# A change to a kernel

A Trainium2 kernel in Tile. Each change is traced through the code before it is run; then its result is given, and at the end why.

## The inputs

From the reference program:

~~~python
D_MODEL = 1024
BATCH = 1
SEQ = 512
DEPTH = 2
GRID_W = 64
CTX_LEN = 256
ROPE_BASE = 10000.0
LN_EPS = 1e-6
RMS_EPS = 1e-6
RET_HEADS = 4
RET_HEAD_DIM = 128
RET_WIDTH = RET_HEADS * RET_HEAD_DIM
RET_CHUNK = 128
MLA_HEADS = 4
MLA_Q_RANK = 384
MLA_KV_RANK = 256
MLA_NOPE = 128
MLA_ROPE = 64
MLA_V = 128
MLA_WIDTH = MLA_HEADS * MLA_V
ATTN_BLOCK = 128
LRU_WIDTH = 512
LRU_BLOCKS = 8
LRU_BLOCK = LRU_WIDTH // LRU_BLOCKS
LRU_C = 8.0
LRU_CONV = 4
SSD_HEADS = 8
SSD_HEAD_DIM = 64
SSD_WIDTH = SSD_HEADS * SSD_HEAD_DIM
SSD_GROUPS = 2
SSD_STATE = 128
SSD_CONV = 4
SSD_CHUNK = 128
SSD_XBC = SSD_WIDTH + 2 * SSD_GROUPS * SSD_STATE
N_BRANCH = 4
BRANCH_WIDTH = 512
D_FF = 2816
FFN_CONV = 3
DEEPNORM_ALPHA = (2 * DEPTH) ** 0.25
DEEPNORM_BETA = (8 * DEPTH) ** -0.25
IN_SPLITS = (N_BRANCH * D_MODEL, RET_WIDTH, RET_WIDTH, RET_WIDTH, RET_WIDTH, MLA_Q_RANK, MLA_KV_RANK, MLA_ROPE, LRU_WIDTH, LRU_WIDTH, SSD_WIDTH, SSD_XBC, 2 * SSD_HEADS)
IN_WIDTH = sum(IN_SPLITS)
~~~

The reference program's inputs, by name, type and shape:

~~~text
x: float32 [1, 512, 1024]
c: float32 [1, 1024]
ctx: float32 [1, 256, 1024]
c_ctx: float32 [1024]
ada_w: float32 [2, 1024, 6144]
ada_b: float32 [2, 6144]
w_in: float32 [2, 1024, 9424]
ret_decay: float32 [2, 2, 4]
ret_gn_w: float32 [2, 512]
ret_gn_b: float32 [2, 512]
mla_q_norm: float32 [2, 384]
mla_w_uq: float32 [2, 384, 768]
mla_kv_norm: float32 [2, 256]
mla_w_ukv: float32 [2, 256, 1024]
lru_conv_w: float32 [2, 4, 512]
lru_conv_b: float32 [2, 512]
lru_gate_w: float32 [2, 2, 2, 8, 64, 64]
lru_gate_b: float32 [2, 2, 2, 512]
lru_lambda: float32 [2, 2, 512]
ssd_conv_w: float32 [2, 4, 1024]
ssd_conv_b: float32 [2, 1024]
ssd_dt_bias: float32 [2, 2, 8]
ssd_a_log: float32 [2, 2, 8]
ssd_d: float32 [2, 8]
ssd_norm_w: float32 [2, 512]
w_branch: float32 [2, 4, 512, 1024]
w_out: float32 [2, 1024, 1024]
ln1_w: float32 [2, 1024]
ln1_b: float32 [2, 1024]
ffn_w_up: float32 [2, 1024, 5632]
ffn_conv_w: float32 [2, 3, 5632]
ffn_conv_b: float32 [2, 5632]
ffn_w_down: float32 [2, 2816, 1024]
ln2_w: float32 [2, 1024]
ln2_b: float32 [2, 1024]
~~~

## The kernel

This version passes the check below. Parts that the changes do not touch are left out, as marked.

~~~python
import numpy as np
import concourse.bass as bass
import concourse.tile as tile
from concourse import mybir
F32 = mybir.dt.float32
F32R = mybir.dt.float32r
AF = mybir.ActivationFunctionType
ALU = mybir.AluOpType
AX = mybir.AxisListType
PSUM = bass.MemoryType.PSUM
DRAM = bass.MemoryType.DRAM
P = 128
D = 1024
DEPTH = 2
SEQ = 512
CTX = 256
T = CTX + SEQ
NT = T // P
D_FF = 2816
NF = D_FF // P
LN_EPS = 1e-6
RMS_EPS = 1e-6
ALPHA = (2 * DEPTH) ** 0.25
RET_SCALE = 128 ** -0.5
MLA_SCALE = 192 ** -0.5
GELU_C = (2.0 / np.pi) ** 0.5
SEG_C = (0, CTX)
SEG_L = (CTX, SEQ)
N_SLOT = 32
N_SLOT_FF = 22
N_HALF = 14
_CO = {}
_n = 0
for _name, _w in (("ident", 128), ("cosr", 256), ("sinr", 256), ("cosm", 128), ("sinm", 128), ("posf", 128), ("posb", 128), ("mu", 128), ("ml", 128), ("rowf", 128), ("rowb", 128), ("col", 2), ("sel", 2)):
    _CO[_name] = (_n, _w)
    _n += _w
NCONST = _n
_PO = {}
_n = 0
for _name, _w in (("gn_w", 4), ("gn_b", 4), ("qn", 3), ("kvn", 2), ("lcw", 16), ("lcb", 4), ("lgb", 16), ("lam", 8), ("scw", 32), ("scb", 8), ("snw", 4), ("fcw", 132), ("fcb", 44)):
    _PO[_name] = (_n, _w)
    _n += _w
NPV = _n
NPR = 48
TCOPT = dict(schedule_with_timeline_sim=True)
def MARK(nc, name):
    pass
def trunk(tc, xin, cc, const, pv, pr, rows, ada_b, ada_w, w_in, w_uq, w_ukv, w_lg, w_br, w_out, w_up, w_dn, out):
    nc = tc.nc
    uid = [0]
    def nm(p):
        uid[0] += 1
        return f"{p}{uid[0]}"
    from contextlib import ExitStack
    with ExitStack() as ctx:
        E = ctx.enter_context
        cp = E(tc.tile_pool(name="cp", bufs=1))
        lp = E(tc.tile_pool(name="lp", bufs=1))
        sm = E(tc.tile_pool(name="sm", bufs=4))
        tp = E(tc.tile_pool(name="tp", bufs=4))
        wp = E(tc.tile_pool(name="wp", bufs=3))
        hp = E(tc.tile_pool(name="hp", bufs=16))
        cur = []
        dp = E(tc.tile_pool(name="dp", bufs=1, space=DRAM))
        pg = E(tc.tile_pool(name="pg", bufs=4, space=PSUM))
        pc = E(tc.tile_pool(name="pc", bufs=4, space=PSUM))
        act, dve, pool, pe, sy = nc.scalar, nc.vector, nc.gpsimd, nc.tensor, nc.sync
        def S(dt=F32, w=T):
            return cur[-1].tile([P, w], dt, tag="q" if w == 512 and len(cur) == 2 else "s", name=nm("s"), **({"bufs": N_HALF} if w == 512 and len(cur) == 2 else {}))
        def G():
            return pg.tile([P, 512], F32, tag="g", name=nm("g"))
        def C():
            return pc.tile([P, 512], F32, tag="c", name=nm("c"))
        def small(n, tag="sm", dt=F32):
            return sm.tile([P, n], dt, tag=tag, name=nm(tag))
        def T256(dt=F32, tag="t"):
            return tp.tile([P, 256], dt, tag=tag, name=nm("t"), bufs=3 if tag == "t" else 4)
        def tt(o, a, b, op):
            dve.tensor_tensor(out=o, in0=a, in1=b, op=op)
        def ts(o, a, s1, op0, s2=None, op1=None):
            if s2 is None:
                dve.tensor_scalar(out=o, in0=a, scalar1=s1, scalar2=None, op0=op0)
            else:
                dve.tensor_scalar(out=o, in0=a, scalar1=s1, scalar2=s2, op0=op0, op1=op1)
        def stt(o, a, s, b, op0, op1):
            dve.scalar_tensor_tensor(out=o, in0=a, scalar=s, in1=b, op0=op0, op1=op1)
        MUL, ADD, SUB, MAX, MIN = ALU.mult, ALU.add, ALU.subtract, ALU.max, ALU.min
        cst = cp.tile([P, NCONST], F32, name="cst")
        sy.dma_start(out=cst, in_=const)
        def K(name):
            o, w = _CO[name]
            return cst[:, o:o + w]
        ident = K("ident")
        cosr = K("cosr").rearrange("p (a o b) -> p a o b", a=4, o=1)
        sinr = K("sinr").rearrange("p (a o b) -> p a o b", a=4, o=1)
        cosm = K("cosm").rearrange("p (a o b) -> p a o b", a=4, o=1)
        sinm = K("sinm").rearrange("p (a o b) -> p a o b", a=4, o=1)
        identr = cp.tile([16, 16], F32R, name="identr")
        act.copy(identr, ident[0:16, 0:16])
        nhalf = cp.tile([P, 16], F32, name="nhalf")
        dve.memset(nhalf, -0.5)
        def rpow(o, a):
            pool.tensor_tensor(out=o, in0=a, in1=nhalf[:, 0:a.shape[-1]], op=ALU.pow)
        def unit(ap, f=1024, shape=None):
            with tc.high_priority():
                raw = wp.tile([P, 1024], F32, tag="wr", name=nm("wr"))
                sy.dma_start(out=raw[:, 0:f], in_=ap[:, 0:f])
                hi = wp.tile([P, 1024], F32R, tag="wh", name=nm("wh"))
                act.copy(hi[:, 0:f], raw[:, 0:f])
                lo = wp.tile([P, 1024], F32R, tag="wl", name=nm("wl"))
                tt(lo[:, 0:f], raw[:, 0:f], hi[:, 0:f].bitcast(F32), SUB)
            if shape is None:
                return hi, lo
            a, b = shape
            return (hi[:, 0:f].rearrange("p (a b) -> p a b", a=a), lo[:, 0:f].rearrange("p (a b) -> p a b", a=a))
        def split(src, hi, lo):
            act.copy(hi, src)
            tt(lo, src, hi.bitcast(F32), SUB)
        def mm3(o, sh, sl, mh, ml, start, stop):
            pe.matmul(o, lhsT=sh, rhs=mh, start=start, stop=False)
            pe.matmul(o, lhsT=sh, rhs=ml, start=False, stop=False)
            pe.matmul(o, lhsT=sl, rhs=mh, start=False, stop=stop)
        def fm(wh, wl, nk, x, segs):
            res = []
            for off, n in segs:
                ps = G()
                for k in range(nk):
                    xh, xl = x[k]
                    mm3(ps[:, 0:n], wh[:, k, :], wl[:, k, :], xh[:, off:off + n], xl[:, off:off + n], k == 0, k == nk - 1)
                res.append((ps, off, n))
            return res
        def tm(units, cols, x, pairs):
            ps = {p: G().rearrange("p (a b) -> p a b", a=2) for p in pairs}
            nk_all = sum(n for _, n in units)
            k = 0
            for (wh, wl), n in units:
                for kk in range(n):
                    xh, xl = x[k]
                    for p in pairs:
                        for a in range(2):
                            t0 = (2 * p + a) * P
                            o = ps[p][:, a, 0:cols]
                            sh, sl = xh[:, t0:t0 + P], xl[:, t0:t0 + P]
                            wkh, wkl = wh[:, kk, :], wl[:, kk, :]
                            first = k == 0 and a == 0
                            last = k == nk_all - 1 and a == 1
                            pe.matmul(o, lhsT=sh, rhs=wkh, start=first, stop=False, skip_group_check=True)
                            pe.matmul(o, lhsT=sl, rhs=wkh, start=False, stop=False, skip_group_check=True)
                            pe.matmul(o, lhsT=sh, rhs=wkl, start=False, stop=last, skip_group_check=True)
                    k += 1
            return ps
        def log1p_of(o, u, n):
            w = S()
            d, r, s, s2, h = (w[:, i * n:(i + 1) * n] for i in range(5))
            ts(d, u, 2.0, ADD)
            dve.reciprocal(r, d)
            tt(s, u, r, MUL)
            tt(s2, s, s, MUL)
            ts(h, s2, 2.0 / 17.0, MUL, 2.0 / 15.0, ADD)
            for k in (13, 11, 9, 7, 5, 3, 1):
                tt(h, h, s2, MUL)
                ts(h, h, 2.0 / k, ADD)
            tt(o, h, s, MUL)
        def exp_negabs(o, x, n):
            stt(o, x, -1.0, x, MUL, MIN)
            act.activation(out=o, in_=o, func=AF.Exp)
        cct = cp.tile([P, 16], F32, name="cct")
        sy.dma_start(out=cct, in_=cc)
        cth = small(16, "cth")
        act.activation(out=cth, in_=cct, func=AF.Tanh, scale=0.5)
        stt(cth, cth, 1.0, cct, ADD, MUL)
        sc = cp.tile([P, 8, 4], F32R, name="sc")
        c3 = cth.rearrange("p (a b) -> p a b", a=8)
        act.activation(out=sc[:, :, 0:2], in_=c3, func=AF.Copy, scale=0.5)
        stt(sc[:, :, 2:4], c3, 0.5, sc[:, :, 0:2].bitcast(F32), MUL, SUB)
        modc = [cp.tile([P, 4, 2, 8], F32, name=f"modc{l}") for l in range(DEPTH)]
        modr = [dp.tile([2, 2, 2, 512], F32, name=f"modr{l}") for l in range(DEPTH)]
        sel = K("sel")
        MODV = {0: 0, 1: 1, 3: 2, 4: 3}
        def ada_block(l, b):
            r5 = sm.tile([5, 512], F32, tag="row", name=nm("r5"), bufs=2)
            sy.dma_start(out=r5[4:5, :], in_=ada_b[l:l + 1, b * 512:(b + 1) * 512])
            ps = G()
            for u in range(4):
                wh, wl = unit(ada_w[l, b, u], shape=(2, 512))
                for kk in range(2):
                    k = 2 * u + kk
                    pe.matmul(ps[0:4, :], lhsT=sc[:, k, :], rhs=wh[:, kk, :], start=k == 0, stop=False)
                    pe.matmul(ps[0:4, :], lhsT=sc[:, k, :], rhs=wl[:, kk, :], start=False, stop=k == 7)
                yield
            act.copy(r5[0:4, :], ps[0:4, :])
            vec, half = b // 2, b % 2
            p2 = C()
            if vec in MODV:
                for j in range(4):
                    pe.matmul(p2[:, 2 * j:2 * j + 2], lhsT=r5[:, j * P:(j + 1) * P], rhs=sel[0:5, :], start=j == 0, stop=j == 3, skip_group_check=True)
                o = modc[l][:, MODV[vec], :, 4 * half:4 * half + 4]
                i = p2[:, 0:8].rearrange("p (j s) -> p s j", s=2)
                if vec in (1, 4):
                    ts(o, i, 1.0, ADD)
                else:
                    dve.tensor_copy(o, i)
            else:
                pe.matmul(p2[0:2, :], lhsT=sel[0:5, :], rhs=r5, start=True, stop=True)
                g2 = sm.tile([2, 512], F32, tag="row", name=nm("g2"), bufs=2)
                act.copy(g2, p2[0:2, :])
                sy.dma_start(out=modr[l][0 if vec == 2 else 1, :, half, :], in_=g2)
            yield
        def ada_all(l, blocks):
            for b in blocks:
                yield from ada_block(l, b)
        def drain(g, n=10 ** 9):
            for _ in range(n):
                if next(g, "end") == "end":
                    return
        def ln_stats(halves, eps=LN_EPS):
            st = sm.tile([P, 2, 6], F32, tag="st", name=nm("st"))
            for i, h in enumerate(halves):
                dve.bn_stats(st[:, i, :], h)
            mv = small(2, "mv")
            dve.bn_aggr(mv, st)
            rs = small(2, "rs")
            ts(rs[:, 0:1], mv[:, 1:2], eps, ADD)
            rpow(rs[:, 1:2], rs[:, 0:1])
            return mv[:, 0:1], rs[:, 1:2]
        def to_hT(l, which, pair, xh, hT):
            strm = 1 if pair == 0 else 0
            t0 = 2 * pair * P
            mc = modc[l]
            for kp in range(4):
                ps = C().rearrange("p (k a b) -> p k a b", k=2, a=2)
                for k2 in range(2):
                    k = 2 * kp + k2
                    for a in range(2):
                        pe.transpose(ps[:, k2, a, :], xh[a][k // 4][:, (k % 4) * P:(k % 4 + 1) * P], ident)
                for k2 in range(2):
                    k = 2 * kp + k2
                    tmp = T256()
                    ts(tmp, ps[:, k2, :, :].rearrange("p a b -> p (a b)"), mc[:, 2 * which + 1, strm, k:k + 1], MUL, mc[:, 2 * which, strm, k:k + 1], ADD)
                    split(tmp, hT[k][0][:, t0:t0 + 256], hT[k][1][:, t0:t0 + 256])
        def new_hT():
            return [(hp.tile([P, T], F32R, tag="h", name=nm("hh")), hp.tile([P, T], F32R, tag="h", name=nm("hl"))) for _ in range(8)]
        def normalise(halves, dst):
            mu, rs = ln_stats(halves)
            for h, d in zip(halves, dst):
                ts(d, h, mu, SUB, rs, MUL)
        def load_gate(l, which, s):
            bc = {}
            for h in range(2):
                bc["g", s, h] = S(w=512)
                sy.dma_start(out=bc["g", s, h], in_=modr[l][which, s, h:h + 1, :].to_broadcast([P, 512]))
            return bc
        def load_bc(l, which):
            bc = load_gate(l, which, 0)
            for i, n in enumerate("wb"):
                for h in range(2):
                    t = S(w=512)
                    sy.dma_start(out=t, in_=rows[l, 2 * which + i:2 * which + i + 1, 512 * h:512 * (h + 1)].to_broadcast([P, 512]))
                    bc[n, h] = t
            return bc
# ... lines 261 to 285 left out
        def tm_wide(units, nk, xsl):
            ps = [[G(), G()] for _ in range(2)]
            for k in range(nk):
                wh, wl = units(k)
                x = xsl(k)
                for a in range(2):
                    xh, xl = x[a]
                    for h in range(2):
                        cs = slice(512 * h, 512 * (h + 1))
                        pe.matmul(ps[a][h], lhsT=xh, rhs=wh[:, cs], start=k == 0, stop=False)
                        pe.matmul(ps[a][h], lhsT=xl, rhs=wh[:, cs], start=False, stop=False)
                        pe.matmul(ps[a][h], lhsT=xh, rhs=wl[:, cs], start=False, stop=k == nk - 1)
            return ps
        def conv(ps, dst, wcol, bcol, taps):
            left = (taps - 1) // 2
            for p, off, n in ps:
                act.activation(out=dst[:, off:off + n], in_=p[:, 0:n], func=AF.Identity, bias=bcol, scale=wcol(left))
                for k in range(taps):
                    s = k - left
                    if s == 0:
                        continue
                    a, b = max(0, -s), n - max(0, s)
                    stt(dst[:, off + a:off + b], p[:, a + s:b + s], wcol(k), dst[:, off + a:off + b], MUL, ADD)
        def layer_prep(l):
            q = {}
            v = lp.tile([P, NPV], F32, tag="pv", name=nm("pv"))
            sy.dma_start(out=v, in_=pv[l])
            r = lp.tile([P, NPR], F32, tag="pr", name=nm("pr"))
            sy.dma_start(out=r, in_=pr[l:l + 1, :].to_broadcast([P, NPR]))
            def V(name, a=0, b=None):
                o, w = _PO[name]
                return v[:, o + a:o + (w if b is None else b)]
# ... lines 318 to 325 left out
            lg = lp.tile([P, 8], F32, tag="lgr", name=nm("lgr"))
# ... lines 327 to 330 left out
            l4 = lp.tile([P, 16], F32, tag="l4", name=nm("l4"))
# ... lines 332 to 334 left out
            gb = lp.tile([P, 16], F32, tag="gb", name=nm("gb"))
# ... lines 336 to 338 left out
            gn = lp.tile([P, 8], F32, tag="gn", name=nm("gn"))
# ... lines 340 to 342 left out
            scw = lp.tile([P, 40], F32, tag="scw", name=nm("scw"))
# ... lines 344 to 346 left out
            fcg = lp.tile([P, 88], F32, tag="fcg", name=nm("fcg"))
# ... lines 348 to 351 left out
            a = lp.tile([P, 1, 16], F32, tag="sa", name=nm("sa"))
# ... lines 353 to 357 left out
        def retention(q, W, hT, full):
# ... lines 359 to 361 left out
            kd = lp.tile([P, 8], F32, tag="kd", name=nm("kd"))
            cd = lp.tile([P, 8], F32, tag="cd", name=nm("cd"))
# ... lines 364 to 378 left out
            V = q["V"]
            vv = {}
            for h in range(4):
                us = [(unit(W(), shape=(4, 256)), 4) for _ in range(2)]
                ps = tm(us, 256, hT, (1, 2, 0))
                qs, ks = S(), S()
                q3 = qs.rearrange("p (a b) -> p a b", a=6)
# ... lines 386 to 390 left out
                if h % 2 == 0:
                    us = [(unit(W(), shape=(4, 256)), 4) for _ in range(2)]
                    ps = tm(us, 256, hT, (1, 2, 0))
                    for j in range(2):
                        t = S()
# ... lines 396 to 399 left out
                wh, wl = unit(W(), shape=(8, 128))
                gps = fm(wh, wl, 8, hT, [SEG_L] + ([SEG_C] if full else []))
                gs = S()
                for p, off, n in gps:
# ... lines 404 to 433 left out
                for d, order, vs in ((0, (0, 1, 2, 3, 4, 5), vf), (1, (1, 0, 5, 4, 3, 2), vb)):
# ... lines 435 to 437 left out
                    for i, c in enumerate(order[:-1]):
                        if i % 4 == 0:
                            kv = C()
                        o = kv[:, (i % 4) * P:(i % 4 + 1) * P]
                        pe.matmul(o, lhsT=k3[:, c, :], rhs=vs[:, c * P:(c + 1) * P], start=True, stop=True)
                        nxt = order[i + 1]
                        if i == 0:
# ... lines 445 to 449 left out
                mv = sm.tile([P, 6, 2], F32, tag="mvr", name=nm("mvr"))
                rs = sm.tile([P, 2, 6], F32, tag="rsr", name=nm("rsr"))
                for c0, cn in ((2, 4),) + (((0, 2),) if full else ()):
                    ps = C()
                    for c in range(cn):
                        cs = slice((c0 + c) * P, (c0 + c + 1) * P)
                        pe.matmul(ps[:, c * P:(c + 1) * P], lhsT=kT[:, cs], rhs=qT[:, cs], start=True, stop=True)
                    g = S(w=512).rearrange("p (a b) -> p a b", a=4)
                    tt(g[:, 0:cn, :], ps[:, 0:cn * P].rearrange("p (a b) -> p a b", a=cn), dm[:, h:h + 1, :].to_broadcast([P, cn, P]), MUL)
# ... lines 459 to 488 left out
        def mla_proj(q, W, hT, full):
            V = q["V"]
            dt = lp.tile([P, 6, 16], F32, tag="dt", name=nm("dt"))
# ... lines 492 to 497 left out
            us = [(unit(W(), shape=(4, 256)), 4) for _ in range(2)]
            ps = tm(us, 256, hT, qp)
            for p in qp:
                act.copy(a[p][:, :, 0:256], ps[p])
            us = [(unit(W(), 832, shape=(4, 208)), 4) for _ in range(2)]
            ps = tm(us, 208, hT, (1, 2, 0))
            for p in (1, 2, 0):
                if p in qp:
                    act.copy(a[p][:, :, 256:384], ps[p][:, :, 0:P])
                act.copy(b[p][:, :, 256:320], ps[p][:, :, P:192])
                dve.tensor_copy(dt[:, 2 * p:2 * p + 2, :], ps[p][:, :, 192:208])
            us = [(unit(W(), shape=(4, 256)), 4) for _ in range(2)]
            ps = tm(us, 256, hT, (1, 2, 0))
            for p in (1, 2, 0):
                act.copy(b[p][:, :, 0:256], ps[p])
            ss = sm.tile([P, 3, 12], F32, tag="ss", name=nm("ss"))
# ... lines 514 to 547 left out
            for p in (1, 2, 0):
# ... lines 549 to 568 left out
                act.copy(kB[:, 2 * p * P:(2 * p + 2) * P], ps[:, 256:512])
            return lat, (kA, kB), dt
        def mla_core(q, WQ, WK, lat, kr, full):
            outs = []
# ... lines 573 to 629 left out
            for h in range(4):
# ... lines 631 to 633 left out
                for grp in ((2, 3, 4, 5),) + (((0, 1),) if full else ()):
                    ops = C()
                    for gi, t in enumerate(grp):
# ... lines 637 to 640 left out
                        for i, (off, n) in enumerate(ksegs):
                            ps = G()
                            pe.matmul(ps[:, 0:n], lhsT=qn[h][:, qs], rhs=kn[h][:, off:off + n], start=True, stop=False)
                            pe.matmul(ps[:, 0:n], lhsT=q_r[:, qs], rhs=k_r[:, off:off + n], start=False, stop=True)
                            dve.tensor_reduce(out=mx[:, i:i + 1], in_=ps[:, 0:n], axis=AX.X, op=MAX)
                            sps.append((ps, off, n))
# ... lines 647 to 677 left out
        def lru(q, W, WG, hT, full):
            V = q["V"]
            outs = []
            lo_ = 0 if full else CTX
            osl = slice(lo_, T)
            gm = None
            for f in range(4):
                wh, wl = unit(W(), shape=(8, 128))
                ps = fm(wh, wl, 8, hT, [SEG_C, SEG_L])
                u = S()
                conv(ps, u, lambda k: V("lcw", 4 * k + f, 4 * k + f + 1), V("lcb", f, f + 1), 4)
                wh, wl = unit(W(), shape=(8, 128))
                gps = fm(wh, wl, 8, hT, ([SEG_C] if full else []) + [SEG_L])
                gg, t = S(), S()
                for p, off, n in gps:
                    act.copy(gg[:, off:off + n], p[:, 0:n])
                act.activation(out=t[:, osl], in_=gg[:, osl], func=AF.Square)
                ts(t[:, osl], t[:, osl], 0.044715, MUL, 1.0, ADD)
                tt(t[:, osl], t[:, osl], gg[:, osl], MUL)
                act.activation(out=t[:, osl], in_=t[:, osl], func=AF.Tanh, scale=GELU_C)
                stt(gg[:, osl], t[:, osl], 1.0, gg[:, osl], ADD, MUL)
                if f % 2 == 0:
                    gm = wp.tile([P, 1024], F32, tag="wr", name=nm("wg"))
                    sy.dma_start(out=gm, in_=WG(f // 2))
                g4 = gm.rearrange("p (a b) -> p a b", a=8)
                hh = []
                for d in range(2):
                    t0, t1, a_, = S(), S(), S()
                    for g, dst in ((0, t0), (1, t1)):
                        i = 4 * (f % 2) + 2 * d + g
                        j = 8 * d + 4 * g + f
                        for off, n in (SEG_C, SEG_L):
                            z = C()
                            pe.matmul(z[:, 0:n], lhsT=g4[:, i, :], rhs=u[:, off:off + n], start=True, stop=True)
                            act.activation(out=dst[:, off:off + n], in_=z[:, 0:n], func=AF.Tanh, scale=0.5, bias=q["gb"][:, j:j + 1])
                    c = 4 * d + f
                    nsp, psp = q["l4"][:, c:c + 1], q["l4"][:, 8 + c:9 + c]
                    act.activation(out=a_, in_=t0, func=AF.Exp, scale=nsp, bias=nsp)
                    act.activation(out=t0, in_=t0, func=AF.Tanh, scale=psp, bias=psp)
                    s = S()
                    tt(s, a_, a_, MUL)
                    stt(s, s, 1.0, t0, ADD, MUL)
                    act.activation(out=s, in_=s, func=AF.Sqrt, scale=0.25)
                    stt(t1, t1, 1.0, u, ADD, MUL)
                    tt(s, s, t1, MUL)
                    h_ = S()
                    if d == 0:
                        dve.tensor_tensor_scan(out=h_, data0=a_, data1=s, initial=0.0, op0=MUL, op1=ADD)
                    else:
                        dve.tensor_tensor_scan(out=h_[:, 0:CTX][:, ::-1], data0=a_[:, 0:CTX][:, ::-1], data1=s[:, 0:CTX][:, ::-1], initial=0.0, op0=MUL, op1=ADD)
                        dve.tensor_tensor_scan(out=h_[:, CTX:T][:, ::-1], data0=a_[:, CTX:T][:, ::-1], data1=s[:, CTX:T][:, ::-1], initial=h_[:, 0:1], op0=MUL, op1=ADD)
                    hh.append(h_)
                tt(hh[0][:, osl], hh[0][:, osl], hh[1][:, osl], ADD)
                stt(gg[:, osl], hh[0][:, osl], 0.5, gg[:, osl], MUL, MUL)
                oT = (S(F32R), S(F32R))
                split(gg[:, osl], oT[0][:, osl], oT[1][:, osl])
                outs.append(oT)
            return outs
        def ssd(q, W, hT, dt, full):
            V = q["V"]
            qch = list(range(6)) if full else [2, 3, 4, 5]
            dtt = lp.tile([P, 6, 16, 1], F32, tag="dtt", name=nm("dtt"))
# ... lines 740 to 742 left out
            x3 = x.rearrange("p (c x) -> p c x", c=6)
            tt(x3, dt, q["dtb"].rearrange("p (o x) -> p o x", o=1).to_broadcast([P, 6, 16]), ADD)
            exp_negabs(e, x, 96)
            log1p_of(lgp, e, 96)
# ... lines 747 to 749 left out
            ps = C()[:, 0:96].rearrange("p (c x) -> p c x", c=6)
            pe.matmul(ps[:, :, 0:8], lhsT=K("mu"), rhs=dA3[:, :, 0:8], start=True, stop=True)
            pe.matmul(ps[:, :, 8:16], lhsT=K("ml"), rhs=dA3[:, :, 8:16], start=True, stop=True)
            ac = lp.tile([P, 6, 16], F32, tag="ac", name=nm("ac"))
            dve.tensor_copy(ac, ps)
            ps = C()[:, 0:96].rearrange("p (c x) -> p c x", c=6)
            pe.matmul(ps[:, :, 0:8], lhsT=ident[:, P - 1:P].to_broadcast([P, P]), rhs=ac[:, :, 0:8], start=True, stop=True)
            pe.matmul(ps[:, :, 8:16], lhsT=ident[:, 0:1].to_broadcast([P, P]), rhs=ac[:, :, 8:16], start=True, stop=True)
            cdec = lp.tile([P, 6, 16, 1], F32, tag="cdec", name=nm("cdec"))
            wst = lp.tile([P, 6, 16, 1], F32, tag="wst", name=nm("wst"))
            eac = lp.tile([P, 6, 16, 1], F32, tag="eac", name=nm("eac"))
# ... lines 761 to 766 left out
            acT = (sm.tile([16, T], F32R, tag="row", name=nm("acTh"), bufs=2), sm.tile([16, T], F32R, tag="row", name=nm("acTl"), bufs=2))
# ... lines 768 to 776 left out
            for g in range(2):
                def xbc(i, segs):
                    wh, wl = unit(W(), shape=(8, 128))
                    ps = fm(wh, wl, 8, hT, segs)
                    u, t = S(), S()
                    conv(ps, u, lambda k: scw[:, 8 * k + i:8 * k + i + 1], scw[:, 32 + i:33 + i], 4)
                    sl = slice(segs[0][0], T)
                    act.activation(out=t[:, sl], in_=u[:, sl], func=AF.Tanh)
                    stt(u[:, sl], t[:, sl], 1.0, u[:, sl], ADD, MUL)
                    return u
# ... lines 787 to 796 left out
                for c0, cn in ((2, 4),) + (((0, 2),) if full else ()):
                    ps = C()
                    for c in range(cn):
                        cs = slice((c0 + c) * P, (c0 + c + 1) * P)
                        pe.matmul(ps[:, c * P:(c + 1) * P], lhsT=bT[:, cs], rhs=cT[:, cs], start=True, stop=True)
                    for d, mk in ((0, "mu"), (1, "ml")):
                        tt(cb[d][:, c0:c0 + cn, :], ps[:, 0:cn * P].rearrange("p (a b) -> p a b", a=cn), K(mk).rearrange("p (o b) -> p o b", o=1).to_broadcast([P, cn, P]), MUL)
# ... lines 804 to 812 left out
                for d, order in ((0, (0, 1, 2, 3, 4, 5)), (1, (1, 0, 5, 4, 3, 2))):
# ... lines 814 to 816 left out
                    for i, c in enumerate(order[:-1]):
                        xw = T256()
                        tt(xw.rearrange("p (h b) -> p h b", h=4), xt[c // 3][:, c % 3, :].rearrange("p (h b) -> p h b", h=4), wst[:, c, h0:h0 + 4, :].to_broadcast([P, 4, 64]), MUL)
                        ps = C()
                        pe.matmul(ps[:, 0:256], lhsT=bt[:, c, :], rhs=xw, start=True, stop=True)
                        nx = order[i + 1]
                        dst = sd[nx // 3][:, nx % 3, :]
# ... lines 824 to 831 left out
                for hl in range(4):
# ... lines 833 to 836 left out
                    for d in range(2):
# ... lines 838 to 840 left out
                        L = S()
                        L3 = L.rearrange("p (a b) -> p a b", a=6)
                        for off, n in [SEG_L] + ([SEG_C] if full else []):
                            ps = C()
                            lt = identr[:, col:col + 1].to_broadcast([16, P])
                            pe.matmul(ps[:, 0:n], lhsT=lt, rhs=acT[0][:, off:off + n], start=True, stop=False)
                            pe.matmul(ps[:, 0:n], lhsT=lt, rhs=acT[1][:, off:off + n], start=False, stop=True)
                            for c in range(off // P, (off + n) // P):
                                ts(L3[:, c, :], ps[:, c * P - off:(c + 1) * P - off], ac[:, c, col:col + 1], SUB, 0.0, MIN)
# ... lines 850 to 854 left out
                    for c in qch:
                        pe.matmul(ps[:, c, :], lhsT=gm[0][:, c, :], rhs=xd[:, 0, c, :], start=True, stop=False)
                        pe.matmul(ps[:, c, :], lhsT=gm[1][:, c, :], rhs=xd[:, 1, c, :], start=False, stop=True)
                    for s_ in range(2):
                        c0 = max(3 * s_, qch[0])
                        a_, b_ = c0 - 3 * s_, 3
                        stt(y[s_][:, a_:b_, hc], xt[s_][:, a_:b_, hc], q["dskip"][:, h:h + 1], ps[:, c0:3 * s_ + 3, :], MUL, ADD)
                for c in qch:
                    ps = C()
                    ds = [d for d, z in ((0, 0), (1, 1)) if c != z]
                    for j, d in enumerate(ds):
                        pe.matmul(ps[:, j * 256:(j + 1) * 256], lhsT=cT[:, c * P:(c + 1) * P], rhs=st[d][c // 3][:, c % 3, :], start=True, stop=True)
                    yc = y[c // 3][:, c % 3, :]
                    for j, d in enumerate(ds):
                        h0 = 8 * d + 4 * g
                        t = T256()
                        tt(t.rearrange("p (h b) -> p h b", h=4), ps[:, j * 256:(j + 1) * 256].rearrange("p (h b) -> p h b", h=4), eac[:, c, h0:h0 + 4, :].to_broadcast([P, 4, 64]), MUL)
                        tt(yc, yc, t, ADD)
            ss = sm.tile([P, 4, 6], F32, tag="ssz", name=nm("ssz"))
            qp = (1, 2, 0) if full else (1, 2)
            for g in range(2):
                us = [(unit(W(), shape=(4, 256)), 4) for _ in range(2)]
                zp = tm(us, 256, hT, qp)
                for p in qp:
                    z = S(w=512)
                    zf = zp[p].rearrange("p a b -> p (a b)")
                    act.activation(out=z, in_=zf, func=AF.Tanh, scale=0.5)
                    stt(z, z, 1.0, zf, ADD, MUL)
                    for t in range(2):
                        c = 2 * p + t
                        yc = ys[g][c // 3][:, c % 3, :]
                        tt(yc, yc, z[:, t * 256:(t + 1) * 256], MUL)
                        act.activation(out=z[:, t * 256:(t + 1) * 256], in_=yc, func=AF.Square, accum_out=ss[:, g, c:c + 1])
            c0 = qch[0]
            tt(ss[:, 2, c0:], ss[:, 0, c0:], ss[:, 1, c0:], ADD)
            ts(ss[:, 2, c0:], ss[:, 2, c0:], 1.0 / 512, MUL, 4.0 * RMS_EPS, ADD)
            rpow(ss[:, 3, c0:], ss[:, 2, c0:])
            outs = []
            for g in range(2):
                for c in qch:
                    yc = ys[g][c // 3][:, c % 3, :]
                    ts(yc, yc, ss[:, 3, c:c + 1], MUL)
                for i in range(2):
                    f = 2 * g + i
                    oT = (S(F32R), S(F32R))
                    w = V("snw", f, f + 1)
                    for c0, cn in ((2, 4),) + (((0, 2),) if full else ()):
                        ps = C()
                        for c in range(cn):
                            pe.transpose(ps[:, c * P:(c + 1) * P], ys[g][(c0 + c) // 3][:, (c0 + c) % 3, i * P:(i + 1) * P], ident)
                        cs = slice(c0 * P, (c0 + cn) * P)
                        act.activation(out=oT[0][:, cs], in_=ps[:, 0:cn * P], func=AF.Copy, scale=w)
                        stt(oT[1][:, cs], ps[:, 0:cn * P], w, oT[0][:, cs].bitcast(F32), MUL, SUB)
                    outs.append(oT)
            return outs
        def merge(WG, WB, hT, bo, acc, first, last, full):
            allsl = slice(0 if full else CTX, T)
            segs = [SEG_L] + ([SEG_C] if full else [])
            bw = None
            for f in range(8):
                drain(ada_rest, 3)
                wh, wl = unit(WG(f), shape=(8, 128))
                gp = fm(wh, wl, 8, hT, segs)
                if f % 2 == 0:
                    bw = unit(WB(f // 2), shape=(8, 128))
                o = 4 * (f % 2)
                bp = fm(bw[0][:, o:o + 4, :], bw[1][:, o:o + 4, :], 4, bo, segs)
                t = S()
                for (p, off, n), (b, _, _) in zip(gp, bp):
                    sl = slice(off, off + n)
                    act.activation(out=t[:, sl], in_=p[:, 0:n], func=AF.Tanh, scale=0.5)
                    stt(t[:, sl], t[:, sl], 1.0, b[:, 0:n], ADD, MUL)
                if first:
                    acc.append(dp.tile([P, T], F32, name=nm("acc")))
                else:
                    r = S()
                    sy.dma_start(out=r[:, allsl], in_=acc[f][:, allsl])
                    tt(t[:, allsl], t[:, allsl], r[:, allsl], ADD)
                if last:
                    hi, lo = S(F32R), S(F32R)
                    act.activation(out=hi[:, allsl], in_=t[:, allsl], func=AF.Copy, scale=0.5)
                    stt(lo[:, allsl], t[:, allsl], 0.5, hi[:, allsl].bitcast(F32), MUL, SUB)
                    acc[f] = (hi, lo)
                else:
                    sy.dma_start(out=acc[f][:, allsl], in_=t[:, allsl])
        def phase(n):
            cur[:] = [None] * (n - 1) + [None]
            cm = tc.tile_pool(name=nm("ph"), bufs=(N_SLOT, N_SLOT_FF)[n - 1], reuse_waits="tile")
            cur[-1] = cm.__enter__()
            return cm
        ph = phase(1)
        res = [xin[t * P:(t + 1) * P, :] for t in range(NT)]
        prep = layer_prep(0)
        xin_sb = {}
        hT = new_hT()
        def first_pair(pair):
            xs = []
            for a in range(2):
                hs = []
                for h in range(2):
                    t = S(w=512)
                    sy.dma_start(out=t, in_=res[2 * pair + a][:, 512 * h:512 * (h + 1)])
                    hs.append(t)
                normalise(hs, hs)
                xs.append(hs)
            return xs
        first = {p: first_pair(p) for p in range(3)}
        drain(ada_all(0, (2, 3, 0, 1)))
        for p in (1, 2, 0):
            to_hT(0, 0, p, first[p], hT)
        ada_rest = ada_all(0, (4, 5, 8, 9, 6, 7, 10, 11))
        for l in range(DEPTH):
            full = l < DEPTH - 1
            pairs = (1, 2, 0) if full else (1, 2)
            wi = [0]
            def W():
                wi[0] += 1
                return w_in[l, wi[0] - 1]
            def WGate(b):
                return lambda f: w_in[l, 42 + 8 * b + f]
            def WBr(b):
                return lambda u: w_br[l, b, u]
            acc = []
            MARK(nc, f"ret{l}")
            ro = retention(prep, W, hT, full)
            MARK(nc, f"mlaproj{l}")
            lat, kr, dt = mla_proj(prep, W, hT, full)
            MARK(nc, f"merge0{l}")
            merge(WGate(0), WBr(0), hT, ro, acc, True, False, full)
            MARK(nc, f"mlacore{l}")
            mo = mla_core(prep, lambda u: w_uq[l, u], lambda u: w_ukv[l, u], lat, kr, full)
            MARK(nc, f"merge1{l}")
            merge(WGate(1), WBr(1), hT, mo, acc, False, False, full)
            MARK(nc, f"ssd{l}")
            so = ssd(prep, W, hT, dt, full)
            MARK(nc, f"merge3{l}")
            merge(WGate(3), WBr(3), hT, so, acc, False, False, full)
            MARK(nc, f"lru{l}")
            lo_ = lru(prep, W, lambda u: w_lg[l, u], hT, full)
            MARK(nc, f"merge2{l}")
            merge(WGate(2), WBr(2), hT, lo_, acc, False, True, full)
            MARK(nc, f"wout{l}")
            sl = slice(0 if full else CTX, T)
            aT = acc
            bc = load_bc(l, 0)
            hT2 = new_hT()
            mid = [None] * NT
            ada_next = ada_all(l + 1, (2, 3, 0, 1, 4, 5, 8, 9, 6, 7, 10, 11)) if full else iter(())
            for p in pairs:
                if p == 0:
                    bc.update(load_gate(l, 0, 1))
                for a in range(2):
                    mid[2 * p + a] = dp.tile([P, D], F32, name=nm("mid"))
                ps = tm_wide(lambda k: unit(w_out[l, k]), 8, lambda k: [(aT[k][0][:, (2 * p + a) * P:(2 * p + a + 1) * P], aT[k][1][:, (2 * p + a) * P:(2 * p + a + 1) * P]) for a in range(2)])
                to_hT(l, 1, p, post_norm(p, ps, res, bc, mid, True), hT2)
            MARK(nc, f"up{l}")
            ph.__exit__(None, None, None)
            ph = phase(2)
            V = prep["V"]
            segs = [SEG_L] + ([SEG_C] if full else [])
            sv = []
            for i in range(NF):
                v = S()
                sv.append(v)
                gs = []
                for j in range(2):
                    wh, wl = unit(w_up[l, 2 * i + j], shape=(8, 128))
                    for p, off, n in fm(wh, wl, 8, hT2, segs):
                        if j == 0:
                            g = S(w=512)
                            conv([(p, 0, n)], g, lambda k: prep["fcg"][:, 22 * k + i:22 * k + i + 1], prep["fcg"][:, 66 + i:67 + i], 3)
                            t = S(w=512)
                            act.activation(out=t[:, 0:n], in_=g[:, 0:n], func=AF.Tanh)
                            stt(g[:, 0:n], t[:, 0:n], 1.0, g[:, 0:n], ADD, MUL)
                            gs.append(g)
                        else:
                            conv([(p, off, n)], v, lambda k: V("fcw", 66 + 22 * k + i, 67 + 22 * k + i), V("fcb", 22 + i, 23 + i), 3)
                            tt(v[:, off:off + n], gs.pop(0)[:, 0:n], v[:, off:off + n], MUL)
                    drain(ada_next, 2)
            drain(ada_next)
            MARK(nc, f"down{l}")
            bc = load_bc(l, 1)
            new = [None] * NT
            if full:
                hT = new_hT()
            for p in pairs:
                if p == 0:
                    bc.update(load_gate(l, 1, 1))
                for a in range(2):
                    t = 2 * p + a
                    new[t] = dp.tile([P, D], F32, name=nm("new")) if full else out[(t - 2) * P:(t - 1) * P, :]
                def xsl(k):
                    with tc.high_priority():
                        hi, lo = T256(F32R, "v"), T256(F32R, "v")
                        split(sv[k][:, 2 * p * P:(2 * p + 2) * P], hi, lo)
                    return [(hi[:, a * P:(a + 1) * P], lo[:, a * P:(a + 1) * P]) for a in range(2)]
                ps = tm_wide(lambda k: unit(w_dn[l, k]), NF, xsl)
                xs = post_norm(p, ps, mid, bc, new, full)
                if full:
                    to_hT(l + 1, 0, p, xs, hT)
            res = new
            ph.__exit__(None, None, None)
            MARK(nc, "prep")
            if full:
                ph = phase(1)
                prep = layer_prep(l + 1)
def _tables():
    f = np.float32
    c = np.zeros((P, NCONST), f)
    def put(name, a):
        o, w = _CO[name]
        c[:a.shape[0], o:o + w] = a
    i = np.arange(P)
    put("ident", np.eye(P, dtype=f))
    for dim, cn, sn in ((128, "cosr", "sinr"), (64, "cosm", "sinm")):
        q = dim // 4
        inv = (f(10000.0) ** (-np.arange(q, dtype=f) / f(q))).astype(f)
        t = np.arange(SEQ)
        ang = np.concatenate([(t // 64).astype(f)[:, None] * inv, (t % 64).astype(f)[:, None] * inv], -1).astype(f)
        for n, a in ((cn, np.cos(ang)), (sn, np.sin(ang))):
            put(n, a.reshape(4, P, 2 * q).transpose(1, 0, 2).reshape(P, -1))
    d = i[None, :] - i[:, None]
    put("posf", np.maximum(d, 0))
    put("posb", np.maximum(-d, 0))
    put("mu", d >= 0)
    put("ml", d <= 0)
    put("rowf", np.repeat((i + 1)[None, :], P, 0))
    put("rowb", np.repeat((P - i)[None, :], P, 0))
    put("col", np.stack([P - 1 - i, i], 1))
    put("sel", np.array([[1, 0], [0, 1], [1, 0], [0, 1], [1, 1]], f))
    return c
def _pack(inputs):
    a = {k: np.asarray(v) for k, v in inputs.items()}
    L = DEPTH
    r = {}
    def kt(w, cols):
        w = w[:, cols]
        return w.reshape(w.shape[0] // P, P, -1).transpose(1, 0, 2)
    def fl(x):
        return np.ascontiguousarray(x).reshape(P, -1)
    def pad(x):
        o = np.zeros((P, 1024), np.float32)
        o[:, :x.shape[1]] = x
        return o
# ... lines 1099 to 1103 left out
    def col(x):
        return np.moveaxis(x.reshape(*x.shape[:-1], -1, P), -1, 0).reshape(P, -1)
    pvs, prs, ws = [], [], {k: [] for k in ("ada_w", "w_in", "w_uq", "w_ukv", "w_lg", "w_br", "w_out", "w_up", "w_dn")}
    for l in range(L):
        g = {k: v[l] for k, v in a.items() if k not in ("x", "c", "ctx", "c_ctx")}
# ... lines 1109 to 1113 left out
        def fmu(c0):
            us.append(fl(kt(wi, ar(c0, c0 + P))))
        def tmu(cols):
            m = kt(wi, cols)
            for u in range(2):
                us.append(pad(fl(m[:, 4 * u:4 * u + 4])))
# ... lines 1120 to 1150 left out
        lg = lg.reshape(2, 8, P, P).transpose(0, 2, 1, 3).reshape(2, P, 1024)
        ws["w_lg"].append(lg)
        ws["w_br"].append(np.stack([np.stack([fl(np.concatenate([kt(g["w_branch"][b], (2 * u + j) * P + ar(P)) for j in range(2)], 1)) for u in range(4)]) for b in range(4)]))
        ws["w_out"].append(g["w_out"].reshape(8, P, 1024))
# ... lines 1155 to 1163 left out
_ORDER = ["xin", "cc", "const", "pv", "pr", "rows", "ada_b", "ada_w", "w_in", "w_uq", "w_ukv", "w_lg", "w_br", "w_out", "w_up", "w_dn"]
def kernel(**inputs):
    import concourse.bacc as bacc
    from concourse.bass_utils import run_bass_kernel_spmd
    nc = bacc.Bacc("TRN2", target_bir_lowering=False, num_devices=1)
    packed = _pack(inputs)
    arrays, args = {}, []
    for name in _ORDER:
        x = np.ascontiguousarray(packed[name])
        arrays[f"in_{name}_dram"] = x
        args.append(nc.dram_tensor(f"in_{name}_dram", x.shape, mybir.dt.from_np(x.dtype), kind="ExternalInput").ap())
    args.append(nc.dram_tensor("out_0_dram", (SEQ, D), F32, kind="ExternalOutput").ap())
    with tile.TileContext(nc) as tc:
        trunk(tc, *args)
    r = run_bass_kernel_spmd(nc, [arrays], core_ids=[0])
    return r.results[0]["out_0_dram"].reshape(1, SEQ, D)
~~~

## The check

Each version is built for the chip and then run in the instruction-level simulator with its race detector on. The run must end, and the outputs must be finite and agree with the reference within bounds. A version can fail by a data race, a semaphore race, a deadlock, NaN or inf, wrong values, a read of memory that it has not written, or a refusal by the build. The simulator fills memory that was never written with NaN and refuses most reads of bytes that still belong to an earlier tile. Tile gives a tile its slot at its first write; tiles of one tag take their slots in the order in which the code first writes them, while other ready work may be reordered; a deadlock over slots is found when the kernel is built.

## Change 1, to the kernel above

~~~diff
--- before.py
+++ after.py
@@ -42,7 +42,7 @@
     _n += _w
 NPV = _n
 NPR = 48
-TCOPT = dict(schedule_with_timeline_sim=True)
+TCOPT = dict(schedule_with_timeline_sim=False)
 def MARK(nc, name):
     pass
 def trunk(tc, xin, cc, const, pv, pr, rows, ada_b, ada_w, w_in, w_uq, w_ukv, w_lg, w_br, w_out, w_up, w_dn, out):
@@ -102,7 +102,7 @@
         def rpow(o, a):
             pool.tensor_tensor(out=o, in0=a, in1=nhalf[:, 0:a.shape[-1]], op=ALU.pow)
         def unit(ap, f=1024, shape=None):
-            with tc.high_priority():
+            with tc.high_priority(offset=300):
                 raw = wp.tile([P, 1024], F32, tag="wr", name=nm("wr"))
                 sy.dma_start(out=raw[:, 0:f], in_=ap[:, 0:f])
                 hi = wp.tile([P, 1024], F32R, tag="wh", name=nm("wh"))
@@ -983,14 +983,14 @@
             merge(WGate(0), WBr(0), hT, ro, acc, True, False, full)
             MARK(nc, f"mlacore{l}")
             mo = mla_core(prep, lambda u: w_uq[l, u], lambda u: w_ukv[l, u], lat, kr, full)
+            MARK(nc, f"ssd{l}")
+            so = ssd(prep, W, hT, dt, full)
             MARK(nc, f"merge1{l}")
             merge(WGate(1), WBr(1), hT, mo, acc, False, False, full)
-            MARK(nc, f"ssd{l}")
-            so = ssd(prep, W, hT, dt, full)
+            MARK(nc, f"lru{l}")
+            lo_ = lru(prep, W, lambda u: w_lg[l, u], hT, full)
             MARK(nc, f"merge3{l}")
             merge(WGate(3), WBr(3), hT, so, acc, False, False, full)
-            MARK(nc, f"lru{l}")
-            lo_ = lru(prep, W, lambda u: w_lg[l, u], hT, full)
             MARK(nc, f"merge2{l}")
             merge(WGate(2), WBr(2), hT, lo_, acc, False, True, full)
             MARK(nc, f"wout{l}")
@@ -1044,7 +1044,7 @@
                     t = 2 * p + a
                     new[t] = dp.tile([P, D], F32, name=nm("new")) if full else out[(t - 2) * P:(t - 1) * P, :]
                 def xsl(k):
-                    with tc.high_priority():
+                    with tc.high_priority(offset=300):
                         hi, lo = T256(F32R, "v"), T256(F32R, "v")
                         split(sv[k][:, 2 * p * P:(2 * p + 2) * P], hi, lo)
                     return [(hi[:, a * P:(a + 1) * P], lo[:, a * P:(a + 1) * P]) for a in range(2)]
~~~

### Trace

1. Hunks in order.
 - `TCOPT` flips `schedule_with_timeline_sim` to False.
 - `unit` passes `offset=300` to `tc.high_priority`; tags `wr`, `wh`, `wl`.
 - The layer loop runs `ssd` before `merge1` and `lru` before `merge3`. This touches lifetimes of `mo`, `so`, tag `s`, PSUM tags `g` and `c`, the `W()` counter, the DRAM `acc`, and the points where `ada_rest` is drained.
 - `xsl` passes `offset=300`; tag `v`.

2. `TCOPT`: the printed `kernel` opens `tile.TileContext(nc)` without it, so here the value reaches nothing.

3. `offset=300` alters scheduling priority only. The tiles in `unit` and `xsl`, with their dependencies, stay as they were, and first writes within a tag still follow code order. The Trainium skill does not say how an offset weighs.

4. Does the `W()` counter shift? Its callers run retention, mla_proj, ssd, lru in both versions, and gates use fixed indices `42 + 8 * b + f`. Each unit therefore gets the same weights.

5. Does the DRAM sum break? `merge0` is still first, and `merge2` still carries `last=True`. merge1 and merge3 keep their relative order, and each reloads and stores `acc[f]`. The sum is unchanged.

6. Do the 32 slots of tag `s` suffice? In `lru`, `so` holds 8. At f = 3 there are 6 earlier outputs, plus `u`, `gg`, one `h_`, then `t0, t1, a_, s, h_`: 8 + 6 + 8 = 22. In `merge3`, `so` 8 + `lo_` 8 + `t`, `r` = 18. In `merge2`, 8 + 16 + 2 = 26, as before. For `ssd`, `mo` presumably adds 8 (`mla_core` is partly left out). Names seen in group 1 (ys 4, xt 2, bt, bT, cT, cb 2, st 4, gm 2, xd, L) give about 19, hence about 27. Several allocations are left out, so no failure is shown here.

7. What is left suspended in `ada_rest` when `ssd` starts? Each `ada_block` yields four times in its `u` loop and once at the end: 5 yields. The list `(4, 5, 8, 9, 6, 7, 10, 11)` gives 40. `merge` calls `drain(ada_rest, 3)` for f = 0..7, which is 24 yields. Block 4 uses 1–5, block 5 uses 6–10, block 8 uses 11–15, block 9 uses 16–20. Yields 21–24 are block 6 at u = 0..3. So after `merge0` in layer 0, block 6 stands just before `act.copy(r5[0:4, :], ps[0:4, :])`.

8. What does block 6 hold? `r5` has tag `row`, `bufs=2`, and was already written by `sy.dma_start(out=r5[4:5, :], ...)`. Its last readers are matmuls into `p2`, which are traced only at the next drain. Its `ps` also holds one of four `g` slots. A three-pair `tm` needs 3 more, total 4, so `g` alone is survivable.

9. Where is the next drain? Formerly it was `merge1`, ahead of `ssd`: 16 remaining yields fit in its 24, so the generator was exhausted before `ssd`. Now `ssd` lies between.

10. What does `ssd` take from tag `row`? It creates `acT = (sm.tile([16, T], F32R, tag="row", ..., bufs=2), sm.tile([16, T], F32R, tag="row", ..., bufs=2))`. The order of tag `row` is r5(9), r5(6), acTh, acTl. r5(9) is finished, so acTh takes its slot. The other slot belongs to r5(6). acTh cannot give up its slot early: each decay matmul pair reads `acT[0]` and then `acT[1]` in the later head loops. acTl must wait for r5(6).

11. Can r5(6) finish meanwhile, since its remaining work does not depend on ssd data? Block 6 has vec = 6 // 2 = 3, which is in `MODV`, so four matmuls read `r5` into `p2 = C()`. That tile has tag `c`, four slots, and comes in code order after every `C()` of `ssd`. Those include the decay tiles `pe.matmul(ps[:, 0:n], lhsT=lt, rhs=acT[1][:, off:off + n], ...)`, which need acTl written. Across the two groups, four heads and two directions there are far more than four of them, and all must be first written before `p2`.

12. The cycle: acTl waits for r5(6)'s slot; r5(6) is released only after the matmuls into `p2`; `p2` gets its slot only after `ssd`'s `c` tiles; those need acTl. The left-out lines 768–776 fill `acT`, but the printed readers already require both halves. Priorities cannot break it, because it rests on slot order within the tags.

13. Layer 1 starts with `ada_rest` exhausted, so only layer 0 is affected. The `s` pressure of step 6 is at most a possibility. The forecast is that the build's slot allocation finds the `row`/`c` cycle in layer 0's `ssd`, on every schedule, before any value is computed.

Verdict before the run: it deadlocks (chance of passing: 4 in 100).

### Result

The version deadlocked.

~~~text
DeadlockException: Deadlock detected!
Tile pv2854_16506 (needed by I-16507, InstDMACopy from kernel.py::312) is waiting for a slot of tag 'pv' of pool 'lp' (bufs=1); all of that tag's slots are held by pv3_102.
Tile pr2855_16508 (needed by I-16509, InstDMACopy from kernel.py::314) is waiting for a slot of tag 'pr' of pool 'lp' (bufs=1); all of that tag's slots are held by pr4_104.
Tile acTl912_5290 (needed by I-5296, InstTensorTensor from kernel.py::79) is waiting for a slot of tag 'row' of pool 'sm' (bufs=2); all of that tag's slots are held by acTh911_5289, r5607_3894.
Tile c987_5707 (needed by I-5708, InstMatmult from kernel.py::846) is waiting for a slot of tag 'c' of pool 'pc' (bufs=4); all of that tag's slots are held by c913_5291, c914_5297, c984_5690, c985_5697.
Tile g1056_6101 (needed by I-6102, InstMatmult from kernel.py::120) is waiting for a slot of tag 'g' of pool 'pg' (bufs=4); all of that tag's slots are held by g1033_5938, g1034_5963, g1043_6017, g1044_6042.
Tile wh1150_6570 (needed by I-6571, InstTensorCopy from kernel.py::109) is waiting for a slot of tag 'wh' of pool 'wp' (bufs=3); all of that tag's slots are held by wh1054_6097, wh1063_6175, wh1147_6564.
Tile wr1189_7003 (needed by I-7004, InstDMACopy from kernel.py::107) is waiting for a slot of tag 'wr' of pool 'wp' (bufs=3); all of that tag's slots are held by wr1149_6568, wr1158_6742, wr1161_6748.
If the tiles on a line above must be live at the same time, raise bufs= for their tag or give some of them another tag.
  line 1176, in kernel: with tile.TileContext(nc) as tc:
~~~

## Trying a fix

Steps 7 to 12 found it: acTl912_5290 waits for tag 'row', held by acTh911_5289 and r5607_3894, block 6's r5; c987_5707 is stuck at line 846 behind the full 'c' tag. The moved `ssd` set it off. Finishing block 6 before `ssd` frees r5.

~~~diff
--- before.py
+++ after.py
@@ -984,4 +984,5 @@
             MARK(nc, f"mlacore{l}")
             mo = mla_core(prep, lambda u: w_uq[l, u], lambda u: w_ukv[l, u], lat, kr, full)
+            drain(ada_rest, 1)
             MARK(nc, f"ssd{l}")
             so = ssd(prep, W, hT, dt, full)
~~~

After 24 yields, the 25th runs block 6's copy, its `p2` matmuls and its evacuation, so r5 and its `g` tile no longer depend on `ssd`. The other 15 yields fit in merge1's 24; layer 1 finds the generator exhausted. The moved calls stay. The remaining risk is tag 's': `mo` adds 8 to about 19 tiles in `ssd`, near 27 of 32, with left-out lines uncounted. It is likely to fit, so a pass is expected. Chance of passing: 87 in 100.

The patched version passed the check.

The pass confirms that finishing block 6 before `ssd` breaks the cycle; the patched version was not run on a chip. It cures the fault and keeps the change, giving up only the late tracing of block 6's tail. By the same argument the call should also serve right after `merge0`, but that was not run. Of "r5 and its `g` tile no longer depend on `ssd`", only r5 did: `act.copy` frees that `g` tile and needs nothing from `ssd`. The 's' estimate guessed at left-out lines.

## Why change 1 failed

The rule that decides is the one stated under the check: tiles of one tag are first written in code order. A suspended generator's later tiles therefore queue behind those of the phase traced in between. Before the change, `merge1` drained `ada_rest` to its end before `ssd`, so no `r5` still waited for a tile that queued behind those of `ssd`, and `acT` could take both slots of tag `row`.

On a chip. The build stops while the instructions are being ordered, so no program exists and nothing reaches a chip.

The trace in hindsight. Steps 7 to 12 decided it and hold. Step 10's order of tag `row` is right: block 9 has `vec` 4, which is in `MODV`, so it makes no `g2`. Step 8's remark on `g` was a side matter: the message's four `g` holders do not include block 6's `ps`, which is numbered right after its `r5`, so it no longer held a slot when the build stopped. Step 6 rested partly on left-out lines; no line of the message names tag `s`, and the patched version passed with the new order of `ssd` and `lru`. The priority offsets and the flipped `TCOPT` also remain in the patched version, which passed.

To carry over. When a phase is moved across a generator's drain points, count the yields to see where the generator is suspended, and list the tiles it then holds against the tags and `bufs` that the moved phase needs.
